# A change to a kernel

A Trainium2 kernel in raw Bass. Each change is traced through the code before it is run; then its result is given, and at the end why.

## The inputs

From the reference program:

~~~python
D_MODEL = 2048
BATCH = 1
SEQ = 256
DEPTH = 1
CHUNK = 64
EPS = 1e-6
GMLP_BLOCK = 128
GMLP_WIDTH = D_MODEL // 2
GMLP_GROUPS = 8
GMLP_GROUP_DIM = GMLP_WIDTH // GMLP_GROUPS
HEAD_DIM = 64
N_Q_HEADS = 16
N_KV_HEADS = 4
GQA_GROUP = N_Q_HEADS // N_KV_HEADS
WINDOW = 128
WINDOW_CHUNKS = WINDOW // CHUNK
Q_WIDTH = N_Q_HEADS * HEAD_DIM
KV_WIDTH = N_KV_HEADS * HEAD_DIM
N_BUCKETS = 32
MAX_DISTANCE = 128
D_FF = 4 * D_MODEL
CONV_WIDTH = 3
OFF_U = 0
OFF_V = OFF_U + GMLP_WIDTH
OFF_Q = OFF_V + GMLP_WIDTH
OFF_K = OFF_Q + Q_WIDTH
OFF_KV = OFF_K + KV_WIDTH
OFF_GA = OFF_KV + KV_WIDTH
OFF_GB = OFF_GA + D_MODEL
IN_COLS = OFF_GB + D_MODEL
kernel_name = "hybrid_gmlp_swa_sink_block"
_drawn_inputs = setup_inputs
def setup_inputs(seed: int = 0) -> dict:
    key = jax.random.key(seed)
    ks = jax.random.split(key, 20)
    f32 = jnp.float32
    nrm = lambda k, shp, sc: jax.random.normal(k, shp, f32) * sc
    return {
        "x": nrm(ks[0], (BATCH, SEQ, D_MODEL), 1.0),
        "ln_pre_mix": 1.0 + nrm(ks[1], (D_MODEL,), 0.05),
        "w_in": nrm(ks[2], (D_MODEL, IN_COLS), D_MODEL ** -0.5),
        "ln_v_g": 1.0 + nrm(ks[3], (GMLP_WIDTH,), 0.05),
        "ln_v_b": nrm(ks[4], (GMLP_WIDTH,), 0.02),
        "w_spatial": nrm(ks[5], (GMLP_GROUPS, GMLP_BLOCK, GMLP_BLOCK), GMLP_BLOCK ** -0.5),
        "b_spatial": 1.0 + nrm(ks[6], (GMLP_GROUPS, GMLP_BLOCK), 0.1),
        "rel_bias": nrm(ks[7], (N_BUCKETS, N_Q_HEADS), 0.2),
        "sinks": nrm(ks[8], (N_Q_HEADS,), 0.5),
        "w_a_out": nrm(ks[9], (GMLP_WIDTH, D_MODEL), GMLP_WIDTH ** -0.5),
        "w_b_out": nrm(ks[10], (Q_WIDTH, D_MODEL), Q_WIDTH ** -0.5),
        "w_o": nrm(ks[11], (D_MODEL, D_MODEL), D_MODEL ** -0.5),
        "ln_post_mix": 1.0 + nrm(ks[12], (D_MODEL,), 0.05),
        "ln_pre_ffn": 1.0 + nrm(ks[13], (D_MODEL,), 0.05),
        "w_up": nrm(ks[14], (D_MODEL, 2 * D_FF), D_MODEL ** -0.5),
        "conv_w": nrm(ks[15], (CONV_WIDTH, 2 * D_FF), CONV_WIDTH ** -0.5),
        "w_down": nrm(ks[16], (D_FF, D_MODEL), D_FF ** -0.5),
        "ln_post_ffn": 1.0 + nrm(ks[17], (D_MODEL,), 0.05),
    }
def setup_inputs(seed=0):
    import zlib
    import numpy as np
    out = dict(_drawn_inputs(seed))
    spreads = {}
    factors = {'ln_v_b': 5.617, 'sinks': 8.0}
    for name, (base, spread) in spreads.items():
        noise = np.random.default_rng([zlib.crc32(name.encode()), seed]).standard_normal(out[name].shape)
        drawn = base * np.exp(spread * noise) if base else spread * noise
        out[name] = __import__('jax').numpy.asarray(drawn.astype(out[name].dtype))
    for name, factor in factors.items():
        out[name] = (out[name] * factor).astype(out[name].dtype)
    return out
~~~

## The kernel

This version passes the check below. Parts that the changes do not touch are left out, as marked.

~~~python
import math
from contextlib import ExitStack
import concourse.bass as bass
from concourse import mybir
ALU = mybir.AluOpType
ACT = mybir.ActivationFunctionType
AX = mybir.AxisListType
F32 = mybir.dt.float32
F32R = mybir.dt.float32r
P = 128
S = 256
T = S // P
D = 2048
KD = D // P
GW = 1024
G8 = GW // P
CHUNK = 64
HD = 64
HQ = 16
HKV = 4
REP = HQ // HKV
QW = HQ * HD
KVW = HKV * HD
BUCKETS = 32
FF = 4 * D
EPS = 1e-6
OFF_V = GW
OFF_Q = 2 * GW
OFF_GA = OFF_Q + QW + 2 * KVW
REL = 192
UNIT = 2048
HALF = UNIT // 2
RAW = 4
RING = 4
# ... lines 35 to 43 stand in the diff
N_GATE = N_U + 2 * 2 * GW // GC
N_Y = N_GATE + 2 * 2 * 2 * D // GC
N_WO = N_Y + 2 * 2 * D // GC
N_UP = N_WO + 2 * KD
N_DOWN = N_UP + 2 * 2 * 2 * FF // GC
N_END = N_DOWN + 2 * FF // P
G_QKV = 0
G_U = G_QKV + (QW + 2 * KVW) // GC
G_GATE = G_U + GW // GC
G_Y = G_GATE + 2 * D // GC
G_UP = G_Y + 2 * D // GC
G_END = G_UP + 2 * FF // GC
XPIECES = ((0, 1), (1, 2), (2, 3), (3, 4), (4, 8), (8, 16))
def block_program(nc, x, x_t, pre_gains, w_in, ln_v_g, ln_v_b, w_spatial, b_spatial, rel_bias, sinks, w_a_out, w_b_out,
                  w_o, ln_post_mix, w_up, conv_w, w_down, ln_post_ffn, bucket_onehot, out):
    x = x.rearrange("b s d -> (b s) d")
    out = out.rearrange("b s d -> (b s) d")
    bias_rows = nc.dram_tensor("bias_rows", (CHUNK, HQ * REL), F32, kind="Internal").ap()
    token_forms = nc.dram_tensor("token_forms", (STORED, P, 12 * P), F32, kind="Internal").ap()
    def by_ktile(w):
        return w.rearrange("(k p) c -> p k c", p=P)
    w_in, w_a_out, w_b_out, w_o, w_up, w_down = (by_ktile(w) for w in (w_in, w_a_out, w_b_out, w_o, w_up, w_down))
    with ExitStack() as ctx:
        def sb(name, shape, dt=F32):
            return ctx.enter_context(nc.sbuf_tensor(name, shape, dt))
        def sem(name):
            return ctx.enter_context(nc.semaphore(name))
        raw = sb("raw", [P, RAW, UNIT])
        w_hi = sb("w_hi", [P, RING, HALF], F32R)
        w_lo_padded = sb("w_lo", [P, RING, HALF + P], F32R)
        w_lo = w_lo_padded[:, :, 0:HALF]
        w_lo_shifted = [w_lo_padded[:, slot, 2:2 + HALF] for slot in range(RING)]
        actT = sb("actT", [P, KD, 2, S], F32R)
        xs = sb("xs", [P, 2, RING, S], F32R)
        a_parts = sb("a_parts", [P, 2, 3 * P], F32R)
        token_sums = sb("token_sums", [P, 4, P])
        s_parts = sb("s_parts", [P, 2, 3 * P + 8 * P], F32R)
        ident = sb("ident", [P, P])
        gvec = sb("gvec", [P, 2, KD])
        convw = sb("convw", [P, 3, 2 * FF // P])
        relb = sb("relb", [BUCKETS, HQ])
        onehot = sb("onehot", [BUCKETS, REL])
        sink_nat = sb("sink_nat", [P, HQ])
        sink = sb("sink", [P, HQ])
        rrow = sb("rrow", [P, S])
        stat = sb("stat", [P, 96])
        soft = sb("soft", [P, 7, REP])
        arena = sb("arena", [P, 24640])
        def region(at, *shape):
            size = math.prod(shape)
            v = arena[:, at:at + size]
            names = "abc"[:len(shape)]
            if len(shape) > 1:
                v = v.rearrange(f"p ({' '.join(names)}) -> p {' '.join(names)}", **dict(zip(names, shape)))
            return v
        qT = region(0, HQ * HD // P, S)
        kT = region(2048, HKV, CHUNK + S)
        ksum = region(3328, 2, S)
        vT = region(3840, 2, CHUNK + S)
        vband = region(4480, S // CHUNK, KVW)
        zv = region(5504, T, GW)
        uT = region(7552, G8, S)
        gates = region(9600, 2 * D // P, S)
        bias = region(17792, HQ, 2 * CHUNK)
        bsp = region(19840, G8, P)
        wsT = region(20864, G8, P)
        mask0 = region(21888, P)
        sc = region(22144, REP, 2 * CHUNK)
        pT = region(22656, REP, P)
        q_st = region(23168, 2, P)
        k_st = region(23424, P + CHUNK)
        v_st = region(23616, 2, HD)
        z_st = region(23744, T, P)
        w_st = region(24000, P)
        lo_part = region(24128, 2, S)
        xT = region(9600, KD, S)
        xn = region(5504, T, D)
        relperm = region(13696, HQ)
        lnvg = region(15744, GW)
        lnvb = region(16768, GW)
# ... lines 124 to 133 left out
        ffT = region(4096, FF // P, S)
# ... lines 135 to 233 left out
        gelu_done = sem("gelu_done")
        ff_done = sem("ff_done")
        form_summed = sem("form_summed")
# ... lines 237 to 265 left out
        class Sweep:
            def __init__(self, index, start, units, sevens, src, sums, s123, s4, p_bank, behind=None, block_sums=None):
                self.index, self.start, self.units, self.sevens = index, start, units, sevens
                self.src, self.sums, self.s123, self.s4, self.p_bank = src, sums, s123, s4, p_bank
                self.stored = FIRST[0] if index == 1 else 0
# ... lines 271 to 280 left out
        down0 = Sweep(1, N_DOWN, FF // P // 2, DOWN_SEVENS[0], ffT, yn[0], None, None, 0)
        down1 = Sweep(2, N_DOWN + FF // P, FF // P // 2, DOWN_SEVENS[1], ffT, yn[1], None, None, 4, behind=down0, block_sums=sums1)
        FORMS = (0, len(WO_SEVENS), len(WO_SEVENS) + len(DOWN_SEVENS[0]))
        class Unit:
            def __init__(self, sweep, u):
                self.sweep = sweep
                self.k = 2 * u
                self.before = sweep.start + 2 * u
                self.slot = u % RAW
                self.landed = 16 * (self.before // 2 // RAW + 1)
# ... lines 291 to 302 left out
        class DownUnit(Unit):
            def __init__(self, sweep, u):
                super().__init__(sweep, u)
                self.stored = sweep.stored <= u < STORED
                n = self.forms - FORMS[1]
                self.summed, self.hi, self.lo = WO_SUMS + DOWN_SUMS * n, WO_HALVES + DOWN_HI * n, WO_HALVES + DOWN_LO * n
                self.turn, self.part, self.part_landed = n, n % 2, 16 * (n // 2 + 1)
                used = [w.start + 2 * v + 2 for w in (down0, down1) for v in w.sevens]
                self.part_free = used[n - 2] if n > 1 else N_DOWN
                self.last_seven_done = used[n - 1] if n else N_DOWN
                self.pair = self.place % RING // 2
                before = [Unit(w, v) for w in (down0, down1)[:sweep.index] for v in range(w.stored, STORED)
                          if v not in w.sevens and (w is not sweep or v < u)]
                self.x_lo_at = 16 * (1 + sum(v.place % RING // 2 == self.pair for v in before))
# ... lines 317 to 324 left out
        def _(sp):
# ... lines 326 to 384 left out
            for i in (1, 2):
                units_a(i + N_UP // 8, w_up, i * GC, i * GC + FF)
            with sp.Fori(3, FF // GC) as i:
                for s in range(RAW):
                    if s == 3:
                        store_token_forms(i - 3)
                    load(i + N_UP // 8, s, w_up[:, s % 2 * 8:s % 2 * 8 + 8, bass.ds(i * GC + s // 2 * FF, GC)])
# ... lines 392 to 401 left out
            for sweep in (down0, down1):
                for u in range(sweep.units):
                    unit = DownUnit(sweep, u)
                    sp.wait_ge(lo_ready, unit.before - 6)
# ... lines 406 to 408 left out
                    if sweep is down0 and u == 2:
                        store_token_forms(STORED - 1)
                    if sweep is down0 and u == FIRST[0]:
                        sp.wait_ge(token_forms_stored, 16 * STORED)
                    if sweep.stored <= u - 1 < STORED:
                        load_token_forms(DownUnit(sweep, u - 1))
            sp.wait_ge(lo_ready, down1.sevens_done)
# ... lines 416 to 436 left out
        def _(act):
# ... lines 438 to 460 left out
            def split_rows(which, before, quarter):
                for k in range(4 * quarter, 4 * quarter + 4):
                    act.wait_ge(tr_done, before + k + 1)
# ... lines 464 to 468 left out
            def split_first_rows(which, before, t):
                tokens = slice(t * P, (t + 1) * P)
                for k in range(4):
                    act.wait_ge(tr_done, before + 4 * t + k + 1)
# ... lines 473 to 476 left out
            def root(col, t, before):
                act.wait_ge(ms_done, before + t + 1)
# ... lines 479 to 685 left out
            def middle(sweep, behind_first=None):
                for u in sweep.middle:
                    unit = Unit(sweep, u) if sweep is wo_sweep else DownUnit(sweep, u)
# ... lines 689 to 691 left out
                    elif unit.seven:
                        round_given_blocks(unit)
                        round_block_sums(unit)
                        if unit.first and behind_first:
                            behind_first()
# ... lines 697 to 782 left out
            with act.Fori(3, FF // GC) as it:
# ... lines 784 to 791 left out
            for h in range(2 * FIRST[0]):
                b_half(Unit(down0, h // 2), h % 2)
                if h == 3:
                    copy_out(G_END - 1, 2, N_DOWN)
                    gelu_of(FF // GC - 1)
            act.wait_ge(ff_done, FF // GC)
            middle(down0)
            for h in range(down0.left[0] * 2, FF // P):
                if h == FF // P - 1:
                    copy_p1(down0)
                b_half(Unit(down0, h // 2), h % 2)
            load_root_table(2)
            for h in range(2 * FIRST[1]):
                b_half(Unit(down1, h // 2), h % 2)
# ... lines 806 to 811 left out
            middle(down1, behind_first=first_half_squares)
            for h in range(down1.left[0] * 2, FF // P):
                if h == FF // P - 2:
                    copy_p1(down1)
                b_half(Unit(down1, h // 2), h % 2)
                if h == FF // P - 2:
# ... lines 818 to 827 left out
        def _(dve):
# ... lines 829 to 848 left out
            def recip(col, t, before):
                dve.wait_ge(rt_done, before + t + 1)
                dve.reciprocal(stat[:, RECIP + col + t:RECIP + col + t + 1], stat[:, ROOT + col + t:ROOT + col + t + 1])\
                   .then_inc(rs_done, 1)
                dve.wait_ge(rs_done, before + t + 1)
# ... lines 854 to 861 left out
            def split_rows(which, before, quarter):
                for k in range(4 * quarter, 4 * quarter + 4):
                    dve.wait_ge(hi_split, before + k + 1)
# ... lines 865 to 871 left out
            def split_first_rows(which, before, t):
                tokens = slice(t * P, (t + 1) * P)
                for k in range(4):
                    dve.wait_ge(hi_split, before + 4 * t + k + 1)
# ... lines 876 to 1082 left out
                        branch(g, 0, 2 * i, 0, is_out=first)
                    if h == 7:
                        branch(g + 1, 2, 2 * i, 1)
            y_turn(0, first=True)
            with dve.Fori(1, (N_WO - N_Y) // 8) as i:
                y_turn(i)
            def sweep_out(bank, t, dst, gains, ready, count):
                dve.wait_ge(ready, count)
                dve.tensor_tensor(two(dst), ps[:, bank + 2 * t:bank + 2 * t + 2, :], two(gains), ALU.mult)\
                   .then_inc(sw_out, 1)
            def sum_forms(unit, done):
                n = SUMS * unit.forms
                sweep = unit.sweep
                block = raw[:, unit.slot, :]
                t13, t2, t4 = two(sweep.sums[:, 0, :]), sweep.sums[:, 1, 0:BLK], sweep.sums[:, 1, BLK:2 * BLK]
                b21, b22 = block[:, 2 * BLK:3 * BLK], block[:, 3 * BLK:4 * BLK]
                a11, a21 = sweep.src[:, unit.k, P:S], sweep.src[:, unit.k, 0:P]
                a12, a22 = sweep.src[:, unit.k + 1, P:S], sweep.src[:, unit.k + 1, 0:P]
                s1, s2, s3 = (sweep.s123[:, q * P:(q + 1) * P] for q in range(3))
                dve.wait_ge(lo_ready, done)
                dve.wait_ge(raw_landed[unit.slot], unit.landed)
                dve.tensor_tensor(s1, a21, a22, ALU.add).then_inc(form_summed, 1)
                dve.tensor_tensor(t13, quarters(block)[:, :, 1, :], quarters(block)[:, 0, :, :], ALU.subtract).then_inc(form_summed, 1)
                dve.wait_ge(form_summed, n + 1)
                dve.tensor_tensor(s2, s1, a11, ALU.subtract).then_inc(form_summed, 1)
                dve.tensor_tensor(s3, a11, a21, ALU.subtract).then_inc(form_summed, 1)
                dve.wait_ge(form_summed, n + 2)
                dve.tensor_tensor(t2, b22, sweep.sums[:, 0, 0:BLK], ALU.subtract).then_inc(form_summed, 1)
                dve.wait_ge(form_summed, n + 3)
                dve.tensor_tensor(sweep.s4, a12, s2, ALU.subtract).then_inc(form_summed, 1)
                dve.wait_ge(form_summed, n + 5)
                dve.tensor_tensor(t4, b21, t2, ALU.subtract).then_inc(form_summed, 1)
            def sum_blocks(unit, done):
                sums = unit.sweep.block_sums
                block = raw[:, unit.slot, :]
                t2, t4 = sums[:, 1, 0:BLK], sums[:, 1, BLK:2 * BLK]
                b21, b22 = block[:, 2 * BLK:3 * BLK], block[:, 3 * BLK:4 * BLK]
                dve.wait_ge(lo_ready, done)
                dve.wait_ge(raw_landed[unit.slot], unit.landed)
                dve.tensor_tensor(two(sums[:, 0, :]), quarters(block)[:, :, 1, :], quarters(block)[:, 0, :, :], ALU.subtract)\
                   .then_inc(form_summed, 1)
                dve.wait_ge(form_summed, unit.summed + 1)
                dve.tensor_tensor(t2, b22, sums[:, 0, 0:BLK], ALU.subtract).then_inc(form_summed, 1)
                dve.wait_ge(form_summed, unit.summed + 2)
                dve.tensor_tensor(t4, b21, t2, ALU.subtract).then_inc(form_summed, 1)
            def rest(lo, full, hi):
                return dve.tensor_tensor(lo, full, hi.bitcast(F32), ALU.subtract)
            def rest_of_given(unit):
                n = HALVES_HI * unit.forms
                dve.wait_ge(form_hi, n + 1)
                rest(b_lo[:, B2:BT], raw[:, unit.slot, 2 * BLK:4 * BLK], b_hi[:, B2:BT]).then_inc(form_lo, 1)
                dve.wait_ge(form_hi, n + 2)
                rest(b_lo[:, B1:B2], raw[:, unit.slot, 0:BLK], b_hi[:, B1:B2]).then_inc(form_lo, 1)
                dve.wait_ge(form_hi, n + 3)
                rest(a_lo, given(unit), a_hi).then_inc(form_lo, 1)
            def rest_of_sums(unit):
                n = HALVES_HI * unit.forms
                sweep = unit.sweep
                dve.wait_ge(form_hi, n + 4)
                rest(b_lo[:, BT:BT + 2 * BLK], sweep.sums[:, 0, :], b_hi[:, BT:BT + 2 * BLK]).then_inc(form_lo, 1)
                dve.wait_ge(form_hi, n + 5)
                rest(s_lo[:, 0:3 * P], sweep.s123, s_hi[:, 0:3 * P])
                rest(s_lo[:, 3 * P:4 * P], sweep.s4, s_hi[:, 3 * P:4 * P]).then_inc(form_lo, 1)
                dve.wait_ge(hi_ready, unit.before + 2)
                rest(b_lo[:, BT + 2 * BLK:BT + 4 * BLK], sweep.sums[:, 1, :], b_hi[:, BT + 2 * BLK:BT + 4 * BLK])\
                    .then_inc(lo_ready, 2)
            def rest_of_given_blocks(unit):
                block = raw[:, unit.slot, :]
                dve.wait_ge(form_hi, unit.hi + 3)
                rest(two(pair_lo), quarters(block)[:, :, 0, :], two(pair_hi)).then_inc(form_lo, 1)
                rest(b22_parts[unit.part][1], block[:, 3 * BLK:4 * BLK], b22_parts[unit.part][0]).then_inc(form_lo, 1)
            def rest_of_block_sums(unit):
                sums = unit.sweep.block_sums
                dve.wait_ge(form_hi, unit.hi + 4)
                rest(b_lo[:, BT:BT + 2 * BLK], sums[:, 0, :], b_hi[:, BT:BT + 2 * BLK]).then_inc(form_lo, 1)
                dve.wait_ge(hi_ready, unit.before + 2)
                rest(b_lo[:, BT + 2 * BLK:BT + 4 * BLK], sums[:, 1, :], b_hi[:, BT + 2 * BLK:BT + 4 * BLK])\
                    .then_inc(lo_ready, 2)
            def stored_unit(unit):
                for j in range(2):
# ... lines 1163 to 1169 stand in the diff
                        stored_unit(unit)
                    else:
                        if not unit.first:
# ... lines 1173 to 1178 stand in the diff
                rest(xs[:, 1, slot, :], unit.sweep.src[:, unit.k + j, :], xs[:, 0, slot, :])
                rest(w_lo[:, slot, :], raw[:, unit.slot, j * HALF:(j + 1) * HALF], w_hi[:, slot, :]).then_inc(lo_ready, 1)
            def middle(sweep):
                for u in sweep.middle:
                    unit, after = Unit(sweep, u), Unit(sweep, u + 1)
                    if unit.seven:
                        if not unit.early_sums:
                            sum_forms(unit, unit.before)
                        rest_of_given(unit)
                        rest_of_sums(unit)
                    else:
                        if after.early_sums:
                            sum_forms(after, unit.before)
                        b_half(unit, 0)
                        b_half(unit, 1)
            def sum_products(sweep):
                u, n = sweep.sums, 4 * sweep.index
                p5, p6, p7 = (ps[:, sweep.p_bank + q, :] for q in (1, 2, 3))
                dve.wait_ge(u_copied, sweep.index + 1)
                dve.tensor_tensor(u[:, 1, BLK:SW], p6, u[:, 1, 0:BLK], ALU.add).then_inc(u_summed, 1)
                dve.wait_ge(u_summed, n + 1)
                dve.tensor_tensor(u[:, 0, 0:BLK], p7, u[:, 1, BLK:SW], ALU.add).then_inc(u_summed, 1)
                dve.tensor_tensor(u[:, 1, BLK:SW], p5, u[:, 1, BLK:SW], ALU.add).then_inc(u_summed, 1)
                dve.wait_ge(u_summed, n + 2)
                dve.tensor_tensor(u[:, 0, BLK:SW], p5, u[:, 0, 0:BLK], ALU.add).then_inc(u_summed, 1)
            def add_sums(sweep, used):
                dve.wait_ge(half_used, used)
                dve.wait_ge(u_summed, 4 * sweep.index + 4)
                for t in range(T):
                    part = two(sweep.sums[:, t, :])
                    dve.tensor_tensor(part, ps[:, 4 + 2 * t:6 + 2 * t, :], part, ALU.add).then_inc(c_summed, 1)
            for h in range(2 * WO_SEVENS[0]):
                unit = Unit(wo_sweep, h // 2)
                if h == 2 * WO_SEVENS[0] - 1:
                    sum_forms(Unit(wo_sweep, WO_SEVENS[0]), unit.before + 1)
                b_half(unit, h % 2)
                if h == 1:
                    dve.wait_ge(y_step, YS * (D // GC - 1))
                    branch(G_UP - 2, 0, D // GC - 1, 0)
                if h == 3:
                    branch(G_UP - 1, 2, D // GC - 1, 1)
            middle(wo_sweep)
            for h in range(wo_sweep.left[0] * 2, KD):
                if h == KD - 1:
                    sum_products(wo_sweep)
                b_half(Unit(wo_sweep, h // 2), h % 2)
            for i in range(2):
                m = N_WO // 8 + 2 + i
                for h in range(8):
                    split_xs(m, h, gates[:, 8 * i + h, :])
                    if i == 0 and h == 3:
                        add_sums(wo_sweep, 8 * m)
                    if i == 0 and h == 5:
                        dve.wait_ge(small["gain"], 16)
                        for t in range(T):
                            dve.wait_ge(sq_done, 2 * T + t + 1)
                            dve.tensor_tensor(x1[:, t, 0:SW], wo_sums[:, t, :], gain[:, 0:SW], ALU.mult).then_inc(sw_out, 1)
            m = N_UP // 8
            def residual(piece, t, parts=1):
                if piece == 0:
                    recip(MIX_OUT, t, 2 * T)
                    dve.wait_ge(x2_landed[t], 16)
                if piece == 0 or piece * XC >= SW:
                    dve.wait_ge(sw_out, (T + 1 + (piece * XC - SW) // XC * t + t if piece else t + 1))
                width = XC // parts
                for c0 in range(piece * XC, (piece + 1) * XC, width):
                    part = x1[:, t, c0:c0 + width]
                    dve.scalar_tensor_tensor(out=part, in0=part,
                                             scalar=stat[:, RECIP + MIX_OUT + t:RECIP + MIX_OUT + t + 1],
                                             in1=x2[:, t, c0:c0 + width], op0=ALU.mult, op1=ALU.add).then_inc(x1_done, 1)
            def last_out(c, dst, gains, ready, count):
                cols = slice(c * (SW // 2), (c + 1) * (SW // 2))
                dve.wait_ge(ready, count)
                dve.tensor_tensor(dst[:, cols], ps[:, 2 + c, :], gains[:, cols], ALU.mult).then_inc(sw_out, 1)
            def first_columns_mean(sweep_col, i, sq_count, tot_count):
                dve.wait_ge(sq_done, sq_count)
                part = stat[:, LAST_SUM[i]:LAST_SUM[i] + 1]
                dve.tensor_tensor(part, stat[:, sweep_col + 1:sweep_col + 2], stat[:, sweep_col + T + 1:sweep_col + T + 2],
                                  ALU.add).then_inc(tot_done, 1)
                dve.wait_ge(tot_done, tot_count)
# ... lines 1259 to 1303 left out
            def conv(g, local, it, src, dst, tile0):
                done = CONV * local
                dve.wait_ge(summed, g + 1)
                dve.tensor_tensor(src[:, :, 2:], src[:, :, 2:], rrow[:].unsqueeze(1).broadcast_to([P, 2, S]), ALU.mult)\
                   .then_inc(normed, 1)
                dve.wait_ge(normed, local + 1)
                def w(i, a):
                    return convw[:, i, bass.ds(2 * it + (tile0 + a), 1)]
                for a in range(2):
                    dve.tensor_scalar(dst[:, a, :], src[:, a, 2:2 + S], w(2, a), None, ALU.mult).then_inc(conv_step, 1)
                for i in (1, 0):
                    for a in range(2):
                        dve.wait_ge(conv_step, done + (2 * (1 - i) + a + 1))
                        dve.scalar_tensor_tensor(out=dst[:, a, :], in0=src[:, a, i:i + S], scalar=w(i, a),
                                                 in1=dst[:, a, :], op0=ALU.mult, op1=ALU.add).then_inc(conv_step, 1)
            def gate_half(it, first=False):
                g = 2 * it + G_UP
                if not first:
                    dve.wait_ge(conv_step, 2 * CONV * it)
                add_out(g, 0, gsum[:, :, 2:])
                if not first:
                    dve.wait_ge(gelu_done, it)
                    conv(g, 2 * it, it, gsum, cgate, 0)
            def first_gate_conv():
                dve.wait_ge(small["convw"], 16)
                dve.wait_ge(rrow_tr, 2)
                dve.tensor_copy(rrow[:], ps[:, 4, 0:S]).then_inc(rrow_done, 1)
                dve.wait_ge(rrow_done, 2)
                conv(G_UP, 0, 0, gsum, cgate, 0)
            def value_half(it, first=False):
                g = 2 * it + (G_UP + 1)
                dve.wait_ge(conv_step, 2 * CONV * it + CONV)
                add_out(g, 2, vsum[:, :, 2:])
                if not first:
                    dve.wait_ge(ff_done, it)
                conv(g, 2 * it + 1, it, vsum, cval, FF // P)
            def product(it):
                dve.wait_ge(gelu_done, it + 1)
                dve.wait_ge(conv_step, 2 * CONV * it + 2 * CONV)
                dve.tensor_tensor(ffT[:, bass.ds(2 * it, 2), :], gelu, cval, ALU.mult).then_inc(ff_done, 1)
            def sum_tokens(it):
                at = 2 * it - 4
                def tokens(k, t):
                    return ffT[:, bass.ds(at + k, 1), t * P:(t + 1) * P]
                s1, s2, s3, s4 = (token_sums[:, q:q + 1, :] for q in range(4))
                a11, a21, a12, a22 = tokens(0, 1), tokens(0, 0), tokens(1, 1), tokens(1, 0)
                dve.wait_ge(ff_done, it - 1)
                dve.tensor_tensor(s1, a21, a22, ALU.add).then_inc(tokens_summed, 1)
                dve.tensor_tensor(s3, a11, a21, ALU.subtract).then_inc(tokens_summed, 1)
                dve.wait_ge(tokens_summed, 4 * it - 7)
                dve.tensor_tensor(s2, s1, a11, ALU.subtract).then_inc(tokens_summed, 1)
                dve.wait_ge(tokens_summed, 4 * it - 5)
                dve.tensor_tensor(s4, a12, s2, ALU.subtract).then_inc(tokens_summed, 1)
            def rest_of_tokens(it):
                dve.wait_ge(tokens_hi, 2 * it - 2)
                dve.tensor_tensor(st_x_lo, ffT[:, bass.ds(2 * it - 4, 2), :], st_x_hi.bitcast(F32), ALU.subtract)
                dve.tensor_tensor(st_s_lo, token_sums[:], st_s_hi.bitcast(F32), ALU.subtract).then_inc(tokens_lo, 1)
            def up_turn(it, second=False):
                m = it + N_UP // 8
                for h in range(8):
                    split(m, h)
                    if not second and h == 1:
                        sum_tokens(it)
                    if not second and h == 5:
                        rest_of_tokens(it)
                    if second and h == 1:
                        first_gate_conv()
                    if h == 3:
                        value_half(it - 1, first=second)
                    if h == 7:
                        gate_half(it)
                        product(it - 1)
            gate_half(0, first=True)
            up_turn(1, second=True)
            with dve.Fori(2, FF // GC) as it:
                up_turn(it)
            def rest_of_u():
                for t in range(T):
                    dve.wait_ge(u_rounded, t + 1)
                    dve.tensor_tensor(u_lo[:, t * SW:(t + 1) * SW], yn[1][:, t, :],
                                      u_hi[:, t * SW:(t + 1) * SW].bitcast(F32), ALU.subtract).then_inc(u_rest, 1)
            for h in range(2 * FIRST[0]):
                unit = Unit(down0, h // 2)
                if h == 2 * FIRST[0] - 1:
                    sum_blocks(DownUnit(down0, FIRST[0]), unit.before + 1)
                b_half(unit, h % 2)
                if h == 3:
                    value_half(FF // GC - 1)
                    product(FF // GC - 1)
            dve.wait_ge(ff_done, FF // GC)
            down_middle(down0)
            for h in range(down0.left[0] * 2, FF // P):
                if h == FF // P - 1:
                    sum_products(down0)
                if h // 2 >= STORED:
                    b_half(Unit(down0, h // 2), h % 2)
# ... lines 1400 to 1409 stand in the diff
                if h // 2 >= STORED:
                    b_half(Unit(down1, h // 2), h % 2)
                elif h % 2:
                    stored_unit(DownUnit(down1, h // 2))
                if h == FF // P - 2:
                    rest_of_u()
            dve.wait_ge(small["gain2"], 16)
            for t in range(T):
                dve.wait_ge(sq_done, 5 * T + t + 2)
                dve.tensor_tensor(yn[0][:, t, :], yn[0][:, t, :], gain2[:, 0:SW], ALU.mult).then_inc(sw_out, 1)
            def result(t, sweep, outs, c0=0, c1=SW):
                dve.wait_ge(sw_out, outs)
                part = x1[:, t, sweep * SW + c0:sweep * SW + c1]
                dve.scalar_tensor_tensor(out=part, in0=yn[sweep][:, t, c0:c1],
                                         scalar=stat[:, RECIP + FFN_OUT + t:RECIP + FFN_OUT + t + 1], in1=part,
                                         op0=ALU.mult, op1=ALU.add).then_inc(fin, 1)
            total(FFN_OUT, SWEEP_FFN, 0, 5 * T + 1)
            mean_square(FFN_OUT, D, 0, tot_done, 4)
            sweep_out(0, 0, yn[1][:, 0, :], gain2[:, SW:D], sq_done, 6 * T + 2)
            recip(FFN_OUT, 0, 4 * T)
            result(0, 0, 2 * T + 2)
            result(0, 1, 3 * T + 2)
            first_columns_mean(SWEEP_FFN, 1, 7 * T + 1, 5)
            last_out(0, yn[1][:, 1, :], gain2[:, SW:D], sq_done, 7 * T + 1)
            last_mean(FFN_OUT, 1, 7 * T + 2, 6)
            last_out(1, yn[1][:, 1, :], gain2[:, SW:D], sq_done, 7 * T + 2)
            recip(FFN_OUT, 1, 4 * T)
            result(1, 0, 2 * T + 3, 0, SW // 2)
            result(1, 0, 2 * T + 3, SW // 2, SW)
            result(1, 1, 4 * T + 1, 0, SW // 2)
            result(1, 1, 4 * T + 2, SW // 2, SW)
        @block.tensor
        def _(pe):
            def by_hi(h, at, k, c, bank, start, stop):
                return pe.matmul(ps[:, bank + c, :], w_hi[:, h % RING, at:at + P],
                                 actT[:, k, :, :].rearrange("p a s -> p (a s)"), start=start, stop=stop)
            def by_lo(h, at, k, c, bank, start, stop, step=1):
                return pe.matmul(ps[:, bank + c, 0:S][:, ::step], w_lo_shifted[h % RING][:, at:at + P],
                                 actT[:, k, 0, ::step], start=start, stop=stop)
            def half_a(m, h, k0, bank, rows_before):
                early = h < EARLY
                hi, lo = (early_hi[h], early_lo[h]) if early else (w_hi[:, h % RING, :], w_lo[:, h % RING, :])
                pe.wait_ge(hi_ready, 8 * m + (h + 1))
                for i in range(4):
                    pe.wait_ge(lo_split, rows_before + k0 + i + 1)
                    for c in range(2):
                        pe.matmul(ps[:, bank + c, :], hi[:, i * GC + c * P:i * GC + (c + 1) * P],
                                  actT[:, k0 + i, :, :].rearrange("p a s -> p (a s)"), start=False, stop=False)
                pe.wait_ge(lo_ready, 8 * m + (h + 1))
                for i in range(4):
                    for c in range(2):
                        ins = pe.matmul(ps[:, bank + c, 0:S], lo[:, i * GC + c * P:i * GC + (c + 1) * P],
                                        actT[:, k0 + i, 0, :], start=False, stop=(k0 + i == KD - 1))
                ins.then_inc(half_used, 1)
            def wide_of_tile(m, h, t, columns, bank, rows_before):
                tokens = slice(t * P, (t + 1) * P)
                pe.wait_ge(hi_ready, 8 * m + (h + 1))
                for i in range(4):
                    pe.wait_ge(lo_split, rows_before + 4 * t + i + 1)
                    for c in columns:
                        both = ps[:, bank + c, :].rearrange("p (a s) -> p a s", a=2)[:, :, tokens]
                        pe.matmul(both, early_hi[h][:, i * GC + c * P:i * GC + (c + 1) * P], actT[:, i, :, tokens],
                                  start=(i == 0 and t == 0), stop=False)
            def wide_early(h, c, bank):
                for i in range(4):
                    pe.matmul(ps[:, bank + c, :], early_hi[h][:, i * GC + c * P:i * GC + (c + 1) * P],
                              actT[:, i, :, :].rearrange("p a s -> p (a s)"), start=(i == 0), stop=False)
            def narrow_early(m, h, columns, bank):
                pe.wait_ge(lo_ready, 8 * m + (h + 1))
                for i in range(4):
                    for c in columns:
                        ins = pe.matmul(ps[:, bank + c, 0:S], early_lo[h][:, i * GC + c * P:i * GC + (c + 1) * P],
                                        actT[:, i, 0, :], start=False, stop=False)
                return ins
            def pair_a(m, h0, k0, k_first, k_last, bank, lo_first=False, branch_lo=False, wide_next=False):
                def run_hi(signal):
                    for h in (h0, h0 + 1):
                        pe.wait_ge(hi_ready, 8 * m + (h + 1))
                        if branch_lo:
                            pe.wait_ge(br_lo, h + 1)
# ... lines 1490 to 1669 left out
            def seven_products(unit):
# ... lines 1671 to 1708 left out
                pe.wait_ge(lo_ready, unit.before + 2)
                together((p4, p6)).then_inc(half_used, 2)
            def ordinary(unit, j, first=False, last=False):
                if unit.sweep is not wo_sweep and unit.stored and j == 0:
                    pe.wait_ge(x_lo_landed[unit.pair], unit.x_lo_at)
                half_b(unit.before + j + 1, (unit.place + j) % RING, 4 - unit.sweep.p_bank, first, last)
            def middle(sweep):
                for u in sweep.middle:
                    unit = Unit(sweep, u) if sweep is wo_sweep else DownUnit(sweep, u)
# ... lines 1718 to 1762 left out
            with pe.Fori(1, FF // GC) as it:
# ... lines 1764 to 1769 left out
            for h in range(2 * FIRST[0]):
                ordinary(DownUnit(down0, h // 2), h % 2, first=h == 0)
            pe.wait_ge(summed, G_END)
            middle(down0)
            for h in range(down0.left[0] * 2, FF // P):
                ordinary(DownUnit(down0, h // 2), h % 2, last=h == FF // P - 1)
            pe.wait_ge(u_summed, 8)
            for h in range(2 * FIRST[1]):
                ordinary(DownUnit(down1, h // 2), h % 2, first=h == 0)
            pe.wait_ge(c_summed, 2 * T)
            middle(down1)
            for h in range(down1.left[0] * 2, FF // P - 4):
                ordinary(DownUnit(down1, h // 2), h % 2)
# ... lines 1783 to 1795 left out
def kernel(**inputs):
# ... lines 1797 to 1804 left out
    laid["conv_w"] = inputs["conv_w"].reshape(3, 2 * FF // P, P).transpose(2, 0, 1)
# ... lines 1806 to 1818 left out
~~~

## The check

Each version is built for the chip and then run in the instruction-level simulator with its race detector on. The run must end, and the outputs must be finite and agree with the reference within bounds. A version can fail by a data race, a semaphore race, a deadlock, NaN or inf, wrong values, a read of memory that it has not written, or a refusal by the build. The simulator fills memory that was never written with NaN and refuses most reads of bytes that still belong to an earlier tile.

## Change 1, to the kernel above

~~~diff
--- before.py
+++ after.py
@@ -35,9 +35,9 @@
 GC = 256
 SW = 1024
 STORED = FF // GC - 2
-FIRST = (3, 2)
-DOWN_SEVENS = ((3, 5, 6, 8, 10, 11, 13, 15, 16, 18, 20, 21, 23, 25, 26, 28),
-               (2, 4, 5, 7, 9, 10, 12, 14, 15, 17, 19, 20, 22, 24, 25, 27))
+FIRST = (2, 1)
+DOWN_SEVENS = ((2, 4, 5, 7, 9, 10, 12, 14, 15, 17, 19, 20, 22, 24, 25, 27, 29),
+               (1, 3, 4, 6, 8, 9, 11, 13, 14, 16, 18, 19, 21, 23, 24, 26, 28))
 N_VSG = 0
 N_QKV = N_VSG + KD
 N_U = N_QKV + 2 * 2 * (QW + 2 * KVW) // GC
@@ -1163,7 +1163,7 @@
                     slot = (unit.place + j) % RING
                     dve.wait_ge(hi_ready, unit.before + j + 1)
                     rest(w_lo[:, slot, :], raw[:, unit.slot, j * HALF:(j + 1) * HALF], w_hi[:, slot, :]).then_inc(lo_ready, 1)
-            def down_middle(sweep):
+            def down_middle(sweep, behind_first=None):
                 for u in sweep.middle:
                     unit = DownUnit(sweep, u)
                     if not unit.seven:
@@ -1173,6 +1173,8 @@
                             sum_blocks(unit, unit.before)
                         rest_of_given_blocks(unit)
                         rest_of_block_sums(unit)
+                    if unit.first and behind_first:
+                        behind_first()
             def b_half(unit, j):
                 slot = (unit.place + j) % RING
                 dve.wait_ge(hi_ready, unit.before + j + 1)
@@ -1400,10 +1402,8 @@
                 elif h % 2:
                     stored_unit(DownUnit(down0, h // 2))
             stored_unit(DownUnit(down1, 0))
-            sum_blocks(DownUnit(down1, FIRST[1]), DownUnit(down1, 1).before)
-            stored_unit(DownUnit(down1, 1))
-            add_sums(down0, N_DOWN + FF // P)
-            down_middle(down1)
+            sum_blocks(DownUnit(down1, FIRST[1]), DownUnit(down1, FIRST[1]).before)
+            down_middle(down1, behind_first=lambda: add_sums(down0, N_DOWN + FF // P))
             for h in range(down1.left[0] * 2, FF // P):
                 if h == FF // P - 2:
                     sum_products(down1)
~~~

### Trace

1. Hunks in order.
   - Constants: `FIRST` goes from (3, 2) to (2, 1). `DOWN_SEVENS` goes from 16 to 17 entries per sweep. This moves `FORMS`, `down0.stored`, `left`, `middle` and every count derived from them.
   - `down_middle` gains `behind_first`, called after the first seven's DVE work.
   - DVE start of the second sweep: `stored_unit(DownUnit(down1, 1))` goes. `sum_blocks` takes unit 1. `add_sums(down0, ...)`, which reads PSUM banks 4 to 7 and bumps `c_summed`, moves behind the first seven.

2. Indices. `FF // P` is 64, so there are 32 units per sweep, and `STORED` is 30. down0's last seven is 29, below 30, so its forms exist. Its left units are 30 and 31, h = 60 to 63, all through `b_half`. down1's last seven is 28, leaving units 29 to 31. On DVE h = 59 calls `stored_unit` for unit 29. On PE `range(58, 60)` runs unit 29, and the tail after it is not printed but starts at h = 60 in both versions. `sum_products` and `copy_p1` still sit at h = 63 for down0 and h = 62 for down1. These indices agree.

3. Does SP wait for a store it has not issued? At u = 2, `store_token_forms(STORED - 1)` is followed in the same trip by `wait_ge(token_forms_stored, 16 * STORED)`. The loop stores 0 to 28 and this call stores 29, giving 30 stores and 480. `sum_tokens(31)` handles unit 29 inside `up_turn(31)`, before the sweep. Unit 2's forms are loaded at u = 3, after the wait. No cycle.

4. Does moving `add_sums` deadlock? PE runs down1 h = 0 and 1 into banks 0 to 3, then waits `c_summed` 4. DVE now does `stored_unit(0)`, `sum_blocks(unit 1)`, `rest_of_given_blocks`, `rest_of_block_sums`, then `add_sums`. Its first-seven waits are `form_hi` and `hi_ready`, which ACT raises in `round_given_blocks` and `round_block_sums`. ACT calls its own `behind_first` after both. `add_sums` waits `half_used` N_DOWN + 64, from down0's products, and `u_summed` 8. Nothing here needs a PE product of down1's middle.

5. Does the move expose banks 4 to 7 to PE? `pe.wait_ge(c_summed, 2 * T)` still stands in front of `middle(down1)`, and `add_sums` gives T = 2 increments. down0 contributes 2 and wo_sweep 2, so 4 means both parts have been read. The Trainium skill's PSUM page makes same-bank access by two engines an error, and this wait keeps them apart.

6. Does `sum_blocks` for down1 read its raw block safely? It waits `lo_ready` at the start of unit 1, N_DOWN + 66, which `stored_unit(0)` has just supplied, and `raw_landed` of slot 1. `form_summed` goes by `unit.summed`, derived from the forms. `sums1` was already written at this point before the change, after `stored_unit(0)` and ahead of `add_sums`.

7. First sweep start, DVE, `range(4)`. At h = 3 both conditions fire: `sum_blocks(DownUnit(down0, 2), unit.before + 1)` is issued, then `b_half(unit, 1)`, then `value_half(31)` and `product(31)`. Formerly `sum_blocks` came at h = 5, after both of the latter. The first writes of down0's sums have therefore jumped ahead of the last conv turn.

8. What does that jump lose? `sum_blocks` waits only `lo_ready` and `raw_landed` before writing the sums. No `half_used` wait stands in it. Formerly `value_half` before it had waited on ACT's `copy_out(G_END - 1, 2, N_DOWN)`, whose argument names half N_DOWN, the end of the up products. That chain ordered the sums behind all PE reads of `actT` and behind the conv reads. Now the threshold is N_DOWN + 3, meaning halves 0 to 2 of down0 are split. By the four-slot ring, half 2 reuses the slot of half N_DOWN - 2, so it implies at most `half_used` N_DOWN - 1. The last up half, N_DOWN - 1 in slot 3, is not covered unless increments come in pairs; those lines are left out. Formerly N_DOWN + 5 implied N_DOWN + 1.

9. Is the memory of `yn[0]` shared with something still live? Its definition is left out, as is the default for `block_sums`; `sums` is `yn[0]`, 2 × 1024 floats. The listed SBUF tensors total 56844 floats, 227376 bytes, against 229376, so 2048 more floats (8192 bytes) do not fit outside them. In the arena `ffT` covers 4096 to 20479. Above it are 4160 floats. `gsum` and `vsum` (516 each), `cgate`, `cval` and `gelu` (512 each) need 2568 during the up phase. If they sit there, 1592 remain, fewer than 2048. `x1` fills 4096 floats, the size of the space below `ffT`. So `yn[0]` very likely overlays conv buffers or `actT`, which is dead only after the up products.

10. Consequences of each placement. In `actT`, DVE's writes are unordered with PE matmuls of the last up half. In the conv buffers, they hit bytes that ACT's `gelu_of(31)` writes or reads later in its own stream at h = 3, with no wait between them and `sum_blocks`. Either gives two engines on the same bytes. A placement over `gsum` and spare space alone would escape, since the gate conv is finished by then.

11. Remaining places. ACT's `if h == 3` still fires, as the last trip of `range(4)`. PE's `pe.wait_ge(summed, G_END)` still precedes the middle, which writes banks 0 to 3. `part` parity shifts for down1 (n = 17 gives part 1), with `part_free` and `part_landed` derived from the same n.

12. Weighing. The reordered `add_sums` is closed by `c_summed`, and indices and stores close. The open place is `sum_blocks` for down0 issued ahead of `value_half(31)`, with the transitive `N_DOWN` ordering gone and the space total forcing an overlay. The unseen region lines and `half_used` increments leave doubt. The forecast is a data race on the bytes of down0's block sums.

Verdict before the run: it fails with a data race (chance of passing: 42 in 100).

### Result

The version failed with a data race.

~~~text
RaceCondition: Single-core race (core 0)
WRITE(arena) without proper synchronization with prior op READ(arena) which is Activation instruction #837, but this WRITE is only synchronized with Activation instructions through #833.
Prior Instruction I-1780 : ACT Activation wait:S[ff_done]>=31 out=[dt.float32@arena_set+22536:[[24640, 128], [1, 512]]] in=[dt.float32@arena_set+21512:[[24640, 128], [1, 512]], 0, 1, 0] func=ActivationFunctionType.Gelu_apprx_tanh  update:S[gelu_done]++1
Current Instruction I-3884 : DVE TensorTensor wait:S[form_summed]>=15 out=[dt.float32@arena_set+21504:[[24640, 128], [1, 512]]] in=[dt.float32@raw_set+5632:[[8192, 128], [1, 512]], dt.float32@arena_set+20480:[[24640, 128], [1, 512]]] op=AluOpType.subtract  update:S[form_summed]++1
~~~

## Trying a fix

Steps 7 and 10 found it: with `FIRST[0]` at 2, `sum_blocks` writes `t2` at arena 21504 while ACT #837, `gelu_of(31)`, may still read from 21512. The write must follow `gelu_done` 32 and `product(31)`; the existing `ff_done` wait before `down_middle(down0)` covers both.

~~~diff
--- before.py
+++ after.py
@@ -1387,6 +1387,4 @@
             for h in range(2 * FIRST[0]):
                 unit = Unit(down0, h // 2)
-                if h == 2 * FIRST[0] - 1:
-                    sum_blocks(DownUnit(down0, FIRST[0]), unit.before + 1)
                 b_half(unit, h % 2)
                 if h == 3:
@@ -1394,4 +1392,5 @@
                     product(FF // GC - 1)
             dve.wait_ge(ff_done, FF // GC)
+            sum_blocks(DownUnit(down0, FIRST[0]), DownUnit(down0, FIRST[0]).before)
             down_middle(down0)
             for h in range(down0.left[0] * 2, FF // P):
~~~

`product(31)` waits for `gelu_done` 32 and raises `ff_done` to 32, so the sums now follow the last reads of the conv buffers by both engines. `lo_ready` N_DOWN + 4 is already supplied by the fourth `b_half`, and ACT needs no block sum before its own `ff_done` wait, so no cycle appears. The `form_summed` counts stay. The remaining risk is a second fault in the later `add_sums` or in left-out buffers of the second sweep. Chance of passing: 77 in 100.

The patched version passed the check.

The run confirms that the late call removes the reported race and shows no second fault; the patched version was not run on a chip. It is a cure: the sums are now written after the last gelu and the product that reads `cval`. Given up is the early place of the first block sums in DVE's stream, ahead of the last `b_half`, `value_half` and `product` of the lead-in. The moved `add_sums` and the longer `DOWN_SEVENS` stay, tested only together with the patch.

## Why change 1 failed

The rule is the message's: a write must be ordered after the earlier read. In the kernel before the change `sum_blocks` ran at h = 5, and `product` at h = 3 had already passed `dve.wait_ge(gelu_done, it + 1)`. The skill's overview calls unsynchronised access to the same memory a real hazard. A chip would likely be harmed too (not run): gelu could read block sums, and DVE's later `value_half` would likely overwrite the sums, since `vsum` and `cval` appear to overlap 20480 to 22527.

The trace in hindsight. The forecast was right, by the real cause. Steps 7 to 10 decided it: the early call, the space sum, and `gelu_of(31)` named in step 10.

Step 9 is false in "total 56844 floats, 227376 bytes": the listed tensors give 57036 floats, 228144 bytes. The conclusion survives, with at most 1232 bytes free.

Step 8 credits the `copy_out` chain and passes over `gelu_done` in `product`, the wait that protected the reported read. Its `half_used` reasoning rested on left-out lines, and the overlay was a guess from space.

The message settles the overlay: its second input, `sums[:, 0, 0:BLK]`, starts at arena 20480, so the sums lie in the arena, likely over the conv buffers, and the `actT` alternative drops out. The patched version keeps the moved `add_sums`, so its closing in steps 4 and 5 stands in the simulator.

To carry over. When a shorter lead-in moves a call ahead of another block in a loop, list the waits that block supplied, here `gelu_done` in `product`, and check whether the call's output overlays buffers the block or another engine still uses.
